# A change to a kernel

A Trainium2 kernel in Tile. Each change is traced through the code before it is run; then its result is given, and at the end why.

## The reference

~~~python
import jax, jax.numpy as jnp
from jax import lax
import numpy as np
D_MODEL = 1024
BATCH = 1
SEQ = 4096
DEPTH = 1
CHUNK = 64
Q_BLOCK = 128
EPS = 1e-6
N_HEADS_A = 8
N_KV_A = 2
HEAD_DIM = 64
ROT_DIM = HEAD_DIM // 4
ROPE_THETA = 500000.0
N_IDX_HEADS = 8
IDX_DIM = 32
IDX_ROT_DIM = IDX_DIM // 4
TOPK_MAX = 256
WIDTH_A = N_HEADS_A * HEAD_DIM
POOL_WINDOWS = (2, 4, 8, 16)
N_POOL_GROUPS = 4
POOL_GROUP_DIM = 128
WIDTH_B = N_POOL_GROUPS * POOL_GROUP_DIM
N_BRANCHES = 2
SPLIT_SIZES = (
    WIDTH_A,
    N_KV_A * HEAD_DIM,
    N_KV_A * HEAD_DIM,
    N_IDX_HEADS * IDX_DIM,
    IDX_DIM,
    N_IDX_HEADS,
    WIDTH_A,
    WIDTH_B,
    WIDTH_B,
    N_BRANCHES * D_MODEL,
)
D_IN = int(sum(SPLIT_SIZES))
SPLIT_POINTS = [int(s) for s in np.cumsum(SPLIT_SIZES)[:-1]]
kernel_name = "hybrid_dsa_pool_gated_block"
def rms_norm(t, g):
    tf = t.astype(jnp.float32)
    tf = tf * lax.rsqrt(jnp.mean(tf * tf, axis=-1, keepdims=True) + EPS)
    return (tf * g.astype(jnp.float32)).astype(t.dtype)
def rope_tables(positions, rot_dim):
    half = rot_dim // 2
    inv_freq = ROPE_THETA ** (-jnp.arange(half, dtype=jnp.float32) / half)
    ang = positions.astype(jnp.float32)[..., None] * inv_freq
    return jnp.cos(ang), jnp.sin(ang)
def apply_partial_rope(t, cos, sin):
    half = cos.shape[-1]
    tf = t.astype(jnp.float32)
    c = cos[:, :, None, :]
    s = sin[:, :, None, :]
    t1 = tf[..., :half]
    t2 = tf[..., half:2 * half]
    out = jnp.concatenate([t1 * c - t2 * s, t1 * s + t2 * c, tf[..., 2 * half:]], axis=-1)
    return out.astype(t.dtype)
def dsa_attention(q, k, v, qi, ki, wi, k_sel):
    B, S = q.shape[0], q.shape[1]
    n_blocks = S // Q_BLOCK
    rep = N_HEADS_A // N_KV_A
    key_chunk = jnp.arange(S) // CHUNK
    scale = HEAD_DIM ** -0.5
    def block(i):
        start = i * Q_BLOCK
        qb = lax.dynamic_slice_in_dim(q, start, Q_BLOCK, axis=1)
        qib = lax.dynamic_slice_in_dim(qi, start, Q_BLOCK, axis=1)
        wib = lax.dynamic_slice_in_dim(wi, start, Q_BLOCK, axis=1)
        q_chunk = (start + jnp.arange(Q_BLOCK)) // CHUNK
        allowed = key_chunk[None, :] <= q_chunk[:, None]
        logits = jnp.einsum('bqhd,bsd->bqhs', qib, ki)
        iscore = jnp.einsum('bqhs,bqh->bqs', jax.nn.relu(logits), wib).astype(jnp.float32)
        iscore = jnp.where(allowed[None], iscore, -jnp.inf)
        _, idx = lax.top_k(iscore, k_sel)
        valid = key_chunk[idx] <= q_chunk[None, :, None]
        kg = jax.vmap(lambda kb, ib: kb[ib])(k, idx)
        vg = jax.vmap(lambda vb, ib: vb[ib])(v, idx)
        qg = qb.reshape(B, Q_BLOCK, N_KV_A, rep, HEAD_DIM)
        s = jnp.einsum('bqgrd,bqkgd->bqgrk', qg, kg).astype(jnp.float32) * scale
        s = jnp.where(valid[:, :, None, None, :], s, -jnp.inf)
        p = jax.nn.softmax(s, axis=-1).astype(v.dtype)
        o = jnp.einsum('bqgrk,bqkgd->bqgrd', p, vg)
        return o.reshape(B, Q_BLOCK, N_HEADS_A * HEAD_DIM)
    out = lax.map(block, jnp.arange(n_blocks))
    return out.transpose(1, 0, 2, 3).reshape(B, S, N_HEADS_A * HEAD_DIM)
def multiscale_pool(u, pool_w, pool_scale):
    B, S = u.shape[0], u.shape[1]
    ug = u.astype(jnp.float32).reshape(B, S, N_POOL_GROUPS, POOL_GROUP_DIM)
    cs = jnp.cumsum(ug, axis=1)
    t = jnp.arange(S)
    outs = []
    for g, w in enumerate(POOL_WINDOWS):
        c = cs[:, :, g]
        lagged = jnp.pad(c, ((0, 0), (w, 0), (0, 0)))[:, :S]
        count = jnp.minimum(t + 1, w).astype(jnp.float32)[None, :, None]
        outs.append((c - lagged) / count - ug[:, :, g])
    pooled = jnp.stack(outs, axis=2).astype(u.dtype)
    mixed = jnp.einsum('bsgc,gcd->bsgd', pooled, pool_w)
    return mixed.reshape(B, S, WIDTH_B) * pool_scale
def setup_inputs(seed: int = 0) -> dict:
    key = jax.random.key(seed)
    ks = jax.random.split(key, 13)
    f32 = jnp.float32
    x = jax.random.normal(ks[0], (BATCH, SEQ, D_MODEL), f32)
    offsets = jax.random.randint(ks[1], (BATCH, 1), 0, 100000, dtype=jnp.int32)
    positions = (jnp.arange(SEQ, dtype=jnp.int32)[None, :] + offsets).astype(jnp.int32)
    norm_g = 1.0 + 0.02 * jax.random.normal(ks[2], (DEPTH, D_MODEL), f32)
    w_in = jax.random.normal(ks[3], (DEPTH, D_MODEL, D_IN), f32) * D_MODEL ** -0.5
    merge_bias = 0.02 * jax.random.normal(ks[4], (DEPTH, N_BRANCHES, D_MODEL), f32)
    q_norm_g = 1.0 + 0.02 * jax.random.normal(ks[5], (DEPTH, HEAD_DIM), f32)
    k_norm_g = 1.0 + 0.02 * jax.random.normal(ks[6], (DEPTH, HEAD_DIM), f32)
    pool_w = jax.random.normal(ks[7], (DEPTH, N_POOL_GROUPS, POOL_GROUP_DIM, POOL_GROUP_DIM), f32) * POOL_GROUP_DIM ** -0.5
    pool_scale = 1.0 + 0.1 * jax.random.normal(ks[8], (DEPTH, WIDTH_B), f32)
    w_branch_a = jax.random.normal(ks[9], (DEPTH, WIDTH_A, D_MODEL), f32) * WIDTH_A ** -0.5
    w_branch_b = jax.random.normal(ks[10], (DEPTH, WIDTH_B, D_MODEL), f32) * WIDTH_B ** -0.5
    w_out = jax.random.normal(ks[11], (DEPTH, D_MODEL, D_MODEL), f32) * D_MODEL ** -0.5
    return {"x": x, "positions": positions, "norm_g": norm_g, "w_in": w_in,
            "merge_bias": merge_bias, "q_norm_g": q_norm_g, "k_norm_g": k_norm_g,
            "pool_w": pool_w, "pool_scale": pool_scale, "w_branch_a": w_branch_a,
            "w_branch_b": w_branch_b, "w_out": w_out}
def reference(x, positions, norm_g, w_in, merge_bias, q_norm_g, k_norm_g, pool_w, pool_scale,
              w_branch_a, w_branch_b, w_out):
    B, S = x.shape[0], x.shape[1]
    k_sel = min(TOPK_MAX, S // 4)
    cos_a, sin_a = rope_tables(positions, ROT_DIM)
    cos_i, sin_i = rope_tables(positions, IDX_ROT_DIM)
    for layer in range(DEPTH):
        h = rms_norm(x, norm_g[layer])
        proj = h @ w_in[layer]
        q, k, v, qi, ki, wi, z_a, u_b, z_b, gates = jnp.split(proj, SPLIT_POINTS, axis=-1)
        q = q.reshape(B, S, N_HEADS_A, HEAD_DIM)
        k = k.reshape(B, S, N_KV_A, HEAD_DIM)
        v = v.reshape(B, S, N_KV_A, HEAD_DIM)
        q = apply_partial_rope(rms_norm(q, q_norm_g[layer]), cos_a, sin_a)
        k = apply_partial_rope(rms_norm(k, k_norm_g[layer]), cos_a, sin_a)
        qi = apply_partial_rope(qi.reshape(B, S, N_IDX_HEADS, IDX_DIM), cos_i, sin_i) * (IDX_DIM ** -0.5)
        ki = apply_partial_rope(ki[:, :, None, :], cos_i, sin_i)[:, :, 0, :]
        wi = wi * (N_IDX_HEADS ** -0.5)
        a = dsa_attention(q, k, v, qi, ki, wi, k_sel) * jax.nn.silu(z_a)
        b = multiscale_pool(u_b, pool_w[layer], pool_scale[layer]) * jax.nn.silu(z_b)
        g = jax.nn.sigmoid(gates.reshape(B, S, N_BRANCHES, D_MODEL) + merge_bias[layer])
        y = g[:, :, 0] * (a @ w_branch_a[layer]) + g[:, :, 1] * (b @ w_branch_b[layer])
        x = x + y @ w_out[layer]
    return x
_drawn_inputs = setup_inputs
def setup_inputs(seed=0):
    import zlib
    import numpy as np
    out = dict(_drawn_inputs(seed))
    spreads = {}
    factors = {'norm_g': 5.536, 'merge_bias': 8.0, 'q_norm_g': 8.0, 'k_norm_g': 8.0}
    for name, (base, spread) in spreads.items():
        noise = np.random.default_rng([zlib.crc32(name.encode()), seed]).standard_normal(out[name].shape)
        drawn = base * np.exp(spread * noise) if base else spread * noise
        out[name] = __import__('jax').numpy.asarray(drawn.astype(out[name].dtype))
    for name, factor in factors.items():
        out[name] = (out[name] * factor).astype(out[name].dtype)
    return out
~~~

## The kernel

This version passes the check below. Parts that the changes do not touch are left out, as marked.

~~~python
import math
from bisect import insort
from contextlib import ExitStack
from heapq import heappop, heappush
from statistics import NormalDist
import numpy as np
import concourse.bass as bass
import concourse.tile as tile
from concourse import mybir
F32 = mybir.dt.float32
F32R = mybir.dt.float32r
BF = mybir.dt.bfloat16
# ... lines 13 to 15 left out
OP = mybir.AluOpType
AX = mybir.AxisListType
PSUM = bass.MemoryType.PSUM
DRAM = bass.MemoryType.DRAM
S, D, P = 4096, 1024, 128
NB = S // P
KT = D // P
CH = 512
NCH = S // CH
EPS = 1e-6
C_Q, C_K, C_V, C_QI, C_KI, C_WI = 0, 512, 640, 768, 1024, 1056
C_ZA, C_U, C_ZB, C_GA, C_GB = 1064, 1576, 2088, 2600, 3624
NROW = 1064
# ... lines 29 to 36 left out
LAT = 0.1
# ... lines 38 to 40 left out
FD = 4
# ... lines 42 to 50 left out
PB = 1
SGB = 4
WR = 2
RL = 4
CHN = 4.0
RING = 9984
T_IN = 10.0
STR = 1.0
# ... lines 59 to 68 stand in the diff
    def __init__(self, ring, make):
        self.ring, self.make, self.users, self.t = ring, make, 0, None
class Step:
    def __init__(self, eng, cost, key, fn, after, use):
        self.eng, self.cost, self.key, self.fn, self.use = eng, cost, key, fn, use
        self.wait, self.then, self.ready = 0, [], 0.0
        for x in after:
            self.wait += 1
            x.then.append(self)
        for x in self.use:
            x.users += 1
class Plan:
    def __init__(self):
        self.room, self.make, self.rings, self.steps = {}, {}, {}, []
    def ring(self, name, bufs, make):
        self.room[name], self.make[name], self.rings[name] = bufs, make, []
    def new(self, name):
        return Tile_(name, self.make[name])
    def have(self, name, t=None):
        x = self.new(name)
        x.t = x.make() if t is None else t
        self.rings[name].append(x)
        return x
    def add(self, eng, cost, key, fn, after=(), new=(), use=()):
        s = Step(eng, cost, key, fn, [x for x in after if x is not None], (*new, *use))
        self.steps.append(s)
        return s
    def run(self, lat):
        ring = self.rings
        ready = {}
        busy = {}
        now, order, done, left = 0.0, 0, [], len(self.steps)
        seq = {id(s): i for i, s in enumerate(self.steps)}
        def push(s):
            insort(ready.setdefault(s.eng, []), (s.key, seq[id(s)], s.ready))
# ... lines 104 to 150 left out
class K:
    def __init__(self, tc, a):
        self.tc, self.nc, self.a = tc, tc.nc, a
        self.es = ExitStack()
        self.cp = self.es.enter_context(tc.tile_pool(name="consts", reuse_waits="tile", bufs=1))
        self.dp = self.es.enter_context(tc.tile_pool(name="scratch", bufs=1, space=DRAM))
    def consts(self):
        nc, cp, a = self.nc, self.cp, self.a
        self.esi = ExitStack()
        ci = self.ci = self.esi.enter_context(self.tc.tile_pool(name="constsi", reuse_waits="tile", bufs=1))
        self.flag = cp.tile([P, NB], F32, name="flag")
        self.es1 = ExitStack()
        c1 = self.es1.enter_context(self.tc.tile_pool(name="consts1", reuse_waits="tile", bufs=1))
# ... lines 164 to 174 left out
    def tables(self, pt):
        nc, a = self.nc, self.a
        with self.tc.tile_pool(name="prep", reuse_waits="tile", bufs=1) as sp:
            rows = sp.tile([28, P], F32, name="rows")
# ... lines 179 to 233 left out
    def mm3(self, out, lh, ll, rh, rl, kt):
        nc = self.nc
        for k in range(kt):
            nc.tensor.matmul(out, lh(k), rh(k), start=(k == 0), stop=False)
            nc.tensor.matmul(out, lh(k), rl(k), start=False, stop=False)
            nc.tensor.matmul(out, ll(k), rh(k), start=False, stop=(k == kt - 1))
    def phase1(self):
# ... lines 241 to 245 left out
        with ExitStack() as es:
            sp = es.enter_context(tc.tile_pool(name="p1", reuse_waits="tile", bufs=2))
            esx = ExitStack()
            xp = esx.enter_context(tc.tile_pool(name="p1x", reuse_waits="tile", bufs=2, side="right"))
            wp = es.enter_context(tc.tile_pool(name="p1w", reuse_waits="tile", bufs=1))
            pp = es.enter_context(tc.tile_pool(name="p1ps", reuse_waits="tile", bufs=2, space=PSUM))
            X, H, M, R, W = {}, {}, {}, {}, {}
            gn = xp.tile([P, D], F32, name="gn", bufs=1)
            def ep():
                esx.close()
                self.esr = ExitStack()
                self.early = self.esr.enter_context(tc.tile_pool(name="a2e", reuse_waits="tile", bufs=2, side="right"))
# ... lines 258 to 282 left out
            def project(t, key, c0=0, c1=None):
                if t not in M:
                    M[t] = (pp.tile([P, 1024], F32, name="ma"), pp.tile([P, 512], F32, name="mb"))
                hh, hl = H[t]
                wh, wl = W[key]
                c1 = c1 or wh.shape[2]
                m, o = {"q": (M[t][0], 0), "kv": (M[t][0], 512), "i": (M[t][1], 0)}[key]
                self.mm3(m[:, o + c0:o + c1], lambda k: hh[:, k], lambda k: hl[:, k], lambda k: wh[:, k, c0:c1],
                         lambda k: wl[:, k, c0:c1], KT)
# ... lines 292 to 335 left out
            def weights(key, c0, w):
# ... lines 337 to 340 left out
                for o in range(0, w, 128):
                    e = min(w, o + 128)
                    raw = xp.tile([P, KT, 128], F32, name="wraw", bufs=WR)
# ... lines 344 to 362 left out
            for f in range(2):
                fs = slice(f * 512, f * 512 + 512)
# ... lines 365 to 417 left out
    def on_early(self, part):
# ... lines 419 to 422 left out
        for c0 in ((C_U, C_ZB), (C_GA, C_GA + P), (C_GA + 2 * P,))[part]:
            raw = self.early.tile([P, KT, P], F32, name="wraw", bufs=2)
# ... lines 425 to 434 left out
    def split(self, pool, src, shape, name, bufs=2):
        nc = self.nc
        h = pool.tile(shape, F32R, name=name + "h", bufs=bufs)
        l = pool.tile(shape, F32R, name=name + "l", bufs=bufs)
        nc.scalar.activation(h, src, AF.Copy)
        nc.vector.tensor_tensor(l, src, h.bitcast(F32), op=OP.subtract)
        return h, l
    def guess(self, pl, new, ring, key):
# ... lines 443 to 458 left out
        m1 = 1 / math.sqrt(2 * math.pi)
        m2 = 0.5 - m1 * m1
        m3 = 2 * m1 - 1.5 * m1 + 2 * m1 ** 3
        pc = new("pd")
        def first():
            v.tensor_reduce(ks, self.qn2[:, :, 8], axis=AX.X, op=OP.add)
            v.memset(ones, 1.0 / (S * 32))
        def powers():
# ... lines 467 to 469 left out
            v.tensor_reduce(mu, a1, axis=AX.X, op=OP.add)
            v.tensor_reduce(sd, a2, axis=AX.X, op=OP.add)
            v.tensor_reduce(sk, a3, axis=AX.X, op=OP.add)
        def rest():
            v.tensor_scalar(sd, sd, 1e-20, None, op0=OP.max)
            v.reciprocal(t, sd)
            for _ in range(3):
# ... lines 477 to 483 left out
            v.scalar_tensor_tensor(self.T0, mu, m1, t, op0=OP.mult, op1=OP.add)
# ... lines 485 to 491 left out
        s = pl.add("act", 1.7, key, lambda: nc.scalar.activation(a1, self.qn2[:, :, 0:8], AF.Sqrt, scale=c), [s])
        s = pl.add("dve", 2.0, key, powers, [s])
        s = pl.add("act", 0.2, key, lambda: nc.scalar.activation(sd, sd, AF.Sqrt, scale=m2), [s])
        return pl.add("dve", 3.5, key, rest, [s])
    def phase_index(self):
        nc, tc, a = self.nc, self.tc, self.a
# ... lines 498 to 504 stand in the diff
        rp = es.enter_context(tc.tile_pool(name="a2r", reuse_waits="tile", bufs=1))
        pp = es.enter_context(tc.tile_pool(name="a2ps", reuse_waits="tile", bufs=1, space=PSUM))
        es.enter_context(tc.manual_schedule())
        pl = Plan()
        new = pl.new
        w2 = 2 * P
        hs = [P, 2, KT, P]
        for pool, rings in (
                (pp, {"ps": (2, [P, 1024], F32), "pd": (3, [P, CH], F32), "pt": (1, [P, 4, P], F32)}),
                (self.early, {"wraw": (2, [P, KT, P], F32), "wgh": (5, [P, KT, P], F32R), "wgl": (5, [P, KT, P], F32R),
                              "h00": (1, hs, F32R), "h10": (1, hs, F32R)}),
                (sp, {"h01": (1, hs, F32R), "h11": (1, hs, F32R), "qi": (2, [P, 296], F32), "q4": (2, [P, 4, 4, 32], F32),
                      "qT": (2, [P, 8, P], F32R), "rl": (RL, [P, 1024], F32), "sg": (1, [P, S], mybir.dt.float8e4),
# ... lines 518 to 525 stand in the diff
        v.memset(self.flag, 0.0)
        self.on_early(2)
        ring = rp.tile([P, RING], F32, name="ring")
        mk = [rp.tile([P, 6, 8], I32, name=f"mk{i}") for i in range(2)]
        groups = [[31], [30], [29], [28], [27], [26], [25], [24], [23], [22], [21], [19, 20],
                  [17, 18], [15, 16], [12, 13, 14], [9, 10, 11], [4, 5, 6, 7, 8], [2, 3]]
        where = {}
        for i, g in enumerate(groups):
            n = sum(P * (b + 1) for b in g)
            o = 0 if i % 2 == 0 else RING - n
            for b in g:
                where[b] = ring[:, o:o + P * (b + 1)]
# ... lines 538 to 549 left out
        for i in range(len(groups) + 1):
            t0.append(t0[-1] + span(i))
        r31 = new("qi")
        rows = slice(S - P, S)
        s0 = pl.add("dma", 0.8, -50, lambda: dma(r31.t, self.rowD[rows, C_QI:NROW]), use=[r31])
        k4, pk = new("q4"), new("pt")
        x31 = rp.tile([P, 9, 32], F32, name="si")
        s1 = pl.add("act", 0.4, -50, lambda: act.activation(
            x31, r31.t[:, 0:288].rearrange("p (h d) -> p h d", d=32), AF.Square), [s0], use=[r31])
        n1 = pl.add("dve", 0.4, -50, lambda: v.tensor_reduce(self.qn2[:, NB - 1], x31, axis=AX.X, op=OP.add), [s1])
        def spread():
            act.activation(k4.t[:, 0], bc(r31.t[:, None, 256:288], [P, 4, 32]), AF.Copy)
            act.activation(self.wi[:, NB - 1], r31.t[:, 288:296], AF.Copy)
        s2 = pl.add("act", 0.4, -50, spread, [s0], use=[r31, k4])
# ... lines 564 to 573 left out
        Q = {}
        def prep(b, key):
            q, t = new("qi"), new("qT")
            ld = pl.add("dma", 0.8, key - 10, lambda: dma(q.t[:, 0:256], self.rowD[b * P:(b + 1) * P, C_QI:C_QI + 256]),
                        use=[q])
            out = []
            for f in range(2):
# ... lines 581 to 585 left out
                def turn(q4=q4, pt=pt):
# ... lines 587 to 594 left out
        def scores(b, key, total, free):
            L = P * (b + 1)
            acc = where[b]
            t, have = Q[b]
            adds = []
            os_ = list(range(0, L, 1024))
            while os_:
                k = 3 if len(os_) == 3 else min(2, len(os_))
                some, os_ = os_[:k], os_[k:]
                prev, base = {}, {}
# ... lines 605 to 609 left out
                for h in range(8):
                    for o in some:
# ... lines 612 to 614 left out
                        def mm(ps=ps, o=o, n=n, h=h):
                            for s in range(0, n, 512):
                                e = min(n, s + 512)
                                pe.matmul(ps.t[:, s:e], t.t[:, h], self.kis[:, o + s:o + e], start=True, stop=True)
# ... lines 619 to 627 left out
        def topk(gi, key, scored):
# ... lines 629 to 632 left out
            tk = new("tk")
            nd, hi, lo, s1, s2 = (mk[gi % 2][:, i, :n] for i in range(5))
# ... lines 635 to 639 left out
            def start():
                T, A, B = one(0), two(1), two(3)
# ... lines 642 to 649 left out
            def update(i):
                T, A, B, cur, dd, z0, ss = one(0), two(1), two(3), two(5), two(7), one(11), one(12)
# ... lines 652 to 690 left out
            for i in range(7):
                ev = []
                for j, b in enumerate(g):
                    L = P * (b + 1)
                    sg = new("sg")
# ... lines 696 to 707 left out
        def finish(b, j, key, sg, tk, evals):
            L = P * (b + 1)
# ... lines 710 to 717 left out
            s0 = pl.add("dve", 0.4, key, begin, evals, use=[tk, v9])
# ... lines 719 to 735 left out
            s1 = pl.add("dve", 1.0, key, choose, pieces, use=[v9, cand, tk, sel, j9])
            out = []
            for p in range(n_p):
# ... lines 739 to 743 left out
                out.append(s)
                pl.add("dma", 1.0, key, lambda bt=bt, o=o, n=n: dma(self.biasD[b, :, o:o + n], bt.t[:, :n]), [s], use=[bt])
            return out
        ends, scored = [], {}
        for i, g in enumerate(groups):
# ... lines 749 to 757 left out
            ends.append(topk(i, t0[i + 1] - TKL, scored))
        self.dense(pl, new, rp)
        pl.run(LAT)
        es.close()
# ... lines 762 to 764 left out
    def dense(self, pl, new, rp):
        nc, a = self.nc, self.a
        v, act, pe, po, dma = nc.vector, nc.scalar, nc.tensor, nc.gpsimd, nc.sync.dma_start
        w_in = a["w_in"][0]
        w2 = 2 * P
        cols = {"u": lambda i: [(C_U + i * P, P)], "zb": lambda i: [(C_ZB + i * P, P)],
                "a": lambda i: [(C_GA + i * P, P)], "b": lambda i: [(C_GB + i * P, P)],
                "za": lambda i: [(C_ZA + i * 64, 64), (C_ZA + 256 + i * 64, 64)]}
        gates = [("a", i) for i in range(8)] + [("b", i) for i in range(8)] + [("za", i) for i in range(4)]
        sweeps = [[("u", g), ("zb", g)] + gates[3 * g:3 * g + 3] for g in range(4)] + [gates[12:16], gates[16:20]]
        halo, wm = [], []
        mr = pl.have("sgm").t.rearrange("p (g c) -> p g c", c=P)
        dma(mr, a["pool_w"][0].rearrange("g p c -> p g c"))
        for g in range(4):
            wm.append(self.split(rp, mr[:, g], [P, P], f"wm{g}", bufs=1))
# ... lines 780 to 786 stand in the diff
            u, sg, zs, x0, x1 = new("u"), new("sgm"), new("zsm"), new("s0"), new("s1")
            k = t - DEV
            def first():
                act.activation(u.t[:, 16:], pu.t[:, :w2], AF.Copy)
                act.activation(sg.t[:, :w2], pz.t[:, :w2], AF.Sigmoid)
            e0 = pl.add("pool", 0.17, k, lambda: po.tensor_copy(u.t[:, 0:16], halo[g]), [chain[g]], use=[u])
            e1 = pl.add("act", 0.62, k, first, done, use=[u, pu, pz, sg])
            def sums():
                po.tensor_copy(halo[g], u.t[:, w2:])
                cur, lo, sh = u.t, 0, 1
                for i in range(g + 1):
                    nx = (x0, x1)[i % 2].t
                    po.tensor_tensor(nx[:, lo + sh:], cur[:, lo + sh:], cur[:, lo:16 + w2 - sh], op=OP.add)
                    cur, lo, sh = nx, lo + sh, sh * 2
                if c == 0:
                    po.tensor_tensor(cur[:, 16:32], cur[:, 16:32], self.cst[:, 32 + 16 * g:48 + 16 * g], op=OP.mult)
            s = chain[g] = pl.add("pool", 0.2 + 0.69 * (g + 1), k, sums, [e0, e1], use=[u, x0] + ([x1] if g else []))
# ... lines 804 to 810 stand in the diff
            s = pl.add("pool", 0.69, k, lambda: po.tensor_tensor(pq.t, cur.t[:, 16:], ph.t.bitcast(F32), op=OP.subtract),
                       [s], use=[cur, ph, pq])
            s = pl.add("pe", 0.33, k, lambda: self.mm3(pm.t[:, :w2], lambda k: wm[g][0], lambda k: wm[g][1],
# ... lines 814 to 826 stand in the diff
            cs = slice(c * w2, (c + 1) * w2)
            if kind == "za":
                zs = new("zsm")
                s = pl.add("act", 0.36, k, lambda: act.activation(sg.t[:, :w2], pd.t[:, :w2], AF.Sigmoid), done,
                           use=[sg, pd])
                s = pl.add("dve", 0.34, k, lambda: v.tensor_tensor(zs.t, pd.t[:, :w2], sg.t[:, :w2], op=OP.mult), [s],
                           use=[sg, pd, zs])
                pl.add("dma", 0.7, k, lambda: dma(self.gD[16 + i, :, cs], zs.t), [s], use=[zs])
            else:
# ... lines 836 to 853 stand in the diff
                    o += w
            x = pl.add("dma", 2.8, t - WLD, load, use=[raw])
            h = pl.add("act", 0.95, t - WSP, lambda: act.activation(hi.t, raw.t, AF.Copy), [x], use=[raw, hi])
            l = pl.add("pool", 2.3, t - WSP, lambda: po.tensor_tensor(lo.t, raw.t, hi.t.bitcast(F32), op=OP.subtract),
                       [h], use=[raw, hi, lo])
            W[s, m] = (hi, lo, l)
# ... lines 860 to 866 stand in the diff
                    weight(s, m, kind, i, t + m * unit)
            for c in range(S // w2):
                H = []
                lds = []
                for i in range(2):
                    if s == c == 0:
                        H.append(pl.have(f"h{i}0", self.first_h[i]))
                        continue
                    h = new(f"h{i}{turn % 2}")
                    H.append(h)
                    lds.append(pl.add("dma", 5.4, t - HLD, lambda h=h, i=i, c=c: dma(
                        h.t.bitcast(F32), self.hD[i][c * 2:c * 2 + 2].rearrange("t p k n -> p t k n")), use=[h]))
                turn += 1
                pu = None
                for m, (kind, i) in enumerate(mine):
                    pd = new("pd")
                    wh, wl, have = W[s, m]
                    prev = None
                    for half in range(2):
                        def mm(half=half, pd=pd, wh=wh, wl=wl, H=H):
                            out = pd.t[:, :w2].rearrange("p (r n) -> p r n", n=P)
                            for k in range(4 * half, 4 * half + 4):
                                r1, r2 = H[0].t[:, :, k], H[1].t[:, :, k]
                                pe.matmul(out, wh.t[:, k], r1, start=(k == 0), stop=False)
                                pe.matmul(out, wh.t[:, k], r2, start=False, stop=False)
# ... lines 892 to 938 stand in the diff
            sp = es.enter_context(tc.tile_pool(name="x", reuse_waits="tile", bufs=1))
            pp = es.enter_context(tc.tile_pool(name="xps", reuse_waits="tile", bufs=1, space=PSUM))
            one = sp.tile([P, 1], F32, name="one")
            nc.vector.memset(one, 1.0)
            pc = pp.tile([1, NB], F32, name="pc")
            nc.tensor.matmul(pc, one, self.flag, start=True, stop=True)
            cnt = sp.tile([1, NB + 1], I32, name="cnt")
            tot = sp.tile([1, 1], F32, name="tot")
            nc.vector.tensor_reduce(tot, pc, axis=AX.X, op=OP.add)
            nc.vector.tensor_copy(cnt[:, 0:NB], pc)
            nc.vector.tensor_copy(cnt[:, NB:NB + 1], tot)
            total = nc.values_load(cnt[0:1, NB:NB + 1], min_val=0, max_val=S)
# ... lines 951 to 955 left out
    def exact_block(self, b):
        nc, tc, a = self.nc, self.tc, self.a
        v = nc.vector
        with ExitStack() as es:
            sp = es.enter_context(tc.tile_pool(name="xb", reuse_waits="tile", bufs=1))
            pp = es.enter_context(tc.tile_pool(name="xbps", reuse_waits="tile", bufs=1, space=PSUM))
# ... lines 962 to 969 left out
            for f in range(2):
                pt = pp.tile([P, 4, P], F32, name="pt")
# ... lines 972 to 980 left out
                key = sp.tile([P, 1024], F32, name="key")
# ... lines 982 to 1007 left out
    def phase_attention(self):
        nc, tc, a = self.nc, self.tc, self.a
        self.oD = self.dp.tile([4, P, S], F32, name="oD")
        es = ExitStack()
        sp = es.enter_context(tc.tile_pool(name="b", reuse_waits="tile", bufs=1))
        pp = es.enter_context(tc.tile_pool(name="bps", reuse_waits="tile", bufs=1, space=PSUM))
# ... lines 1014 to 1029 left out
        pl = Plan()
        new = pl.new
        for pool, rings in ((sp, shapes), (pp, banks)):
            for name, (bufs, shape, dt) in rings.items():
                pl.ring(name, bufs, lambda name=name, pool=pool, bufs=bufs, shape=shape, dt=dt: pool.tile(
                    shape, dt, name=name, bufs=bufs))
# ... lines 1036 to 1038 left out
        units = [(b, half) for b in range(NB) for half in range(2)]
        at = [0]
        for b, _ in units:
            at.append(at[-1] + b + 1)
        sp_dma = nc.sync.dma_start
        BI, Q, K_, M, BT, X = {}, {}, {}, {}, {}, {}
        def keys(b):
            rows = slice(b * P, (b + 1) * P)
            L = P * (b + 1)
# ... lines 1048 to 1050 left out
            def load():
                sp_dma(qk.t, self.rowD[rows, 0:640])
                sp_dma(vv[:, b], self.rowD[rows, C_V:C_V + 128])
            ld = pl.add("dma", 2.5, base - 8, load, new=[qk])
# ... lines 1055 to 1080 left out
        def flip(b, k0):
# ... lines 1082 to 1089 left out
            def turn():
# ... lines 1091 to 1098 left out
        def maxima(u):
            b, half = units[u]
            L = P * (b + 1)
            mf = new("mf")
            n_c = -(-L // 1024)
            base, span = (at[u - 1], at[u] - at[u - 1]) if u else (-1, 1)
            last = None
            for j in range(4):
                h = 2 * half + j % 2 + 4 * (j // 2)
                mx = new("mx")
                for c in range(n_c):
# ... lines 1110 to 1112 left out
                    def mm(ps=ps, o=o, n=n, h=h, j=j):
                        for s in range(0, n, 512):
                            e = min(n, s + 512)
                            pe.matmul(ps.t[:, s:e], Q[b][0].t[:, h], ks[:, j // 2, o + s:o + e], start=True, stop=True)
# ... lines 1117 to 1126 left out
            pm = new("st")
# ... lines 1128 to 1136 left out
        def softmax(u):
            b, half = units[u]
            qh, ql = Q[b]
            bt, turned = BT[b]
            acc, pv, prev, pvs, T, E = new("acc"), new("pv"), None, None, {}, {}
            end = at[u + 1]
            for kt in range(b + 1):
# ... lines 1144 to 1179 left out
                if p == 0:
                    prev = E[kt]
                    continue
                def add(tt=tt, p=p, r=r):
                    first = T[0].t if p == 1 else acc.t
                    if r:
                        nc.gpsimd.tensor_tensor(acc.t, first, tt.t, op=OP.add)
                    else:
                        if p == 1:
                            nc.gpsimd.tensor_copy(acc.t[:, 1], first[:, 1])
                        nc.gpsimd.tensor_tensor(acc.t[:, 0], first[:, 0], tt.t[:, 0], op=OP.add)
                prev = pl.add("pool", 2.3 if r else 1.23, i, add, [prev, E[kt], E[kt - r], E[0], E[1]],
# ... lines 1192 to 1201 left out
            s1 = pl.add("pe", 0.5, end + FD, sums, [prev], [ps], [x])
            s2 = pl.add("act", 0.27, end + FD, lambda: act.activation(sm.t, ps.t[:, 0:2], AF.Copy), [s1], [sm], [ps])
            pt, rl, r4, po = new("st"), new("rl"), new("r4"), new("st")
# ... lines 1205 to 1213 left out
            s5 = pl.add("act", 0.31, end + FD + FE, lambda: act.activation(r4.t, bc(rl.t[:, :, :, None], [P, 2, 2, 64]),
                                                                        AF.Copy), [s4], [r4], [rl])
            s6 = pl.add("pe", 0.22, end + FD + 2 * FE,
                        lambda: transpose2(po, lambda i: r4.t[:, i].rearrange("p g d -> p (g d)"), 2), [s5], [po], [r4])
            s7 = pl.add("dve", 0.34, end + FD + 2 * FE,
                        lambda: v.tensor_tensor(ov.t, po.t[:, 0:2], ov.t, op=OP.mult), [s6, evac], use=[po, ov])
            def store():
                for i in range(2):
                    sp_dma(self.oD[2 * half + i, :, b * P:(b + 1) * P], ov.t[:, i])
            pl.add("dma", 2.0, end, store, [s7], use=[ov])
# ... lines 1224 to 1230 left out
        pl.run(LAT)
        es.close()
    def half_query(self, pl, new, key, db, q2, qh, ql, f, done, transpose2):
        nc = self.nc
        pt = new("st")
        sl = slice(f * 4, f * 4 + 4)
        t = pl.add("pe", 0.43, key,
                   lambda: transpose2(pt, lambda h: q2.t[:, f * 4 + h].rearrange("p r d -> p (r d)"), 4),
                   [db], [pt], [q2])
        hi = pl.add("act", 0.48, key, lambda: nc.scalar.activation(qh.t[:, sl], pt.t, AF.Copy), [t],
                    [qh] if f == 0 else [], [pt] + ([qh] if f else []))
        lo = pl.add("dve", 0.61, key, lambda: nc.vector.tensor_tensor(ql.t[0:64, sl], pt.t[0:64],
                                                                    qh.t[0:64, sl].bitcast(F32), op=OP.subtract),
                    [hi], [ql] if f == 0 else [], [pt, qh] + ([ql] if f else []))
# ... lines 1245 to 1325 stand in the diff
    c[:, 0:12] = np.array(INV_FREQ, np.float32)
    c[:, 12:21] = np.arange(9)
    c[:, 21:30] = np.arange(9) - 1
    for g in range(4):
        w = 2 << g
        c[:, 32 + 16 * g:48 + 16 * g] = [w / min(t + 1, w) for t in range(16)]
    nd = NormalDist()
    target = 252.5
    for b in range(2, NB):
        for half in range(2):
            n = P * b + 64 * (half + 1)
# ... lines 1337 to 1339 left out
            for i, x in enumerate(v):
                c[64 * half:64 * half + 64, 96 + NB * i + b] = x
# ... lines 1342 to 1345 left out
NAMES = ("x", "positions", "norm_g", "w_in", "merge_bias", "q_norm_g", "k_norm_g", "pool_w", "pool_scale",
         "w_branch_a", "w_branch_b", "w_out")
def kernel(x, positions, norm_g, w_in, merge_bias, q_norm_g, k_norm_g, pool_w, pool_scale,
           w_branch_a, w_branch_b, w_out):
    import concourse.bacc as bacc
    from concourse.bass_utils import run_bass_kernel_spmd
    values = (x, positions, norm_g, w_in, merge_bias, q_norm_g, k_norm_g, pool_w, pool_scale,
              w_branch_a, w_branch_b, w_out)
# ... lines 1354 to 1356 left out
    a = {n: nc.dram_tensor(n, v.shape, mybir.dt.from_np(v.dtype), kind="ExternalInput").ap()
         for n, v in arrays.items()}
    a["out"] = nc.dram_tensor("out", x.shape, F32, kind="ExternalOutput").ap()
# ... lines 1360 to 1369 left out
~~~

## The check

Each version is built for the chip and then run in the instruction-level simulator with its race detector on. The run must end, and the outputs must be finite and agree with the reference within bounds. A version can fail by a data race, a semaphore race, a deadlock, NaN or inf, wrong values, a read of memory that it has not written, or a refusal by the build. The simulator fills memory that was never written with NaN and refuses most reads of bytes that still belong to an earlier tile. Tile gives a tile its slot at its first write; tiles of one tag take their slots in the order in which the code first writes them, while other ready work may be reordered; a deadlock over slots is found when the kernel is built.

## Change 1, to the kernel above

~~~diff
--- before.py
+++ after.py
@@ -59,10 +59,12 @@
 PRL = 30.0
 TKL = 30.0
 DEV = 30.0
-WLD = 40.0
-WSP = 20.0
+WLD = 150.0
+AB = 5
+YB = 16
+LDC = 10.0
+WSP = 100.0
 HLD = 20.0
-GLD = 3
 def bc(ap, shape):
     return ap.to_broadcast(shape)
 class Tile_:
@@ -498,7 +500,7 @@
         v, act, pe, po, dma = nc.vector, nc.scalar, nc.tensor, nc.gpsimd, nc.sync.dma_start
         self.biasD = self.dp.tile([NB, P, S], BF, name="biasD")
         self.gD = self.dp.tile([20, P, S], F32, name="gD")
-        self.bD = [self.dp.tile([4, P, S], F32, name=f"bD{i}") for i in range(2)]
+        self.bD = self.dp.tile([4, P, S], F32, name="bD")
         w_in = a["w_in"][0]
         es = ExitStack()
         sp = es.enter_context(tc.tile_pool(name="a2", reuse_waits="tile", bufs=1))
@@ -518,8 +520,7 @@
                       "v9": (2, [P, 9], F32), "cand": (2, [P, 32], F32), "sel": (2, [P, 4], F32), "j9": (2, [P, 9], F32),
                       "bt": (2, [P, 1024], BF), "u": (PB, [P, 16 + w2], F32), "s0": (PB, [P, 16 + w2], F32),
                       "s1": (PB, [P, 16 + w2], F32), "zsm": (3, [P, w2], F32), "sgm": (SGB, [P, CH], F32),
-                      "ph": (2, [P, w2], F32R), "pl": (2, [P, w2], F32R), "bh": (PB, [P, w2], F32R),
-                      "bl": (PB, [P, w2], F32R), "tk": (2, [P, 24, 8], F32)})):
+                      "ph": (2, [P, w2], F32R), "pl": (2, [P, w2], F32R), "tk": (2, [P, 24, 8], F32)})):
             for name, (bufs, shape, dt) in rings.items():
                 pl.ring(name, bufs, lambda name=name[:2] if name[0] == "h" else name, pool=pool, bufs=bufs, shape=shape,
                         dt=dt: pool.tile(shape, dt, name=name, bufs=bufs))
@@ -780,7 +781,6 @@
             hl = rp.tile([P, 16], F32, name=f"halo{g}")
             po.memset(hl, 0.0)
             halo.append(hl)
-        stored = {}
         chain = [None] * 4
         def pool(c, g, t, pu, pz, done):
             win = 2 << g
@@ -804,7 +804,7 @@
             m = pl.add("dve", 0.34, k, lambda: v.tensor_tensor(zs.t, pz.t[:, :w2], sg.t[:, :w2], op=OP.mult), [e1],
                        use=[pz, sg, zs])
             cur = (x0, x1)[g % 2]
-            ph, pq, pm, bh, bl = new("ph"), new("pl"), new("pd"), new("bh"), new("bl")
+            ph, pq, pm = new("ph"), new("pl"), new("pd")
             s = pl.add("dve", 0.4, k, lambda: v.scalar_tensor_tensor(
                 cur.t[:, 16:], cur.t[:, 16:], 1.0 / win, u.t[:, 16:], op0=OP.mult, op1=OP.subtract), [s], use=[cur, u])
             s = pl.add("act", 0.31, k, lambda: act.activation(ph.t, cur.t[:, 16:], AF.Copy), [s], use=[cur, ph])
@@ -814,13 +814,7 @@
                                                        lambda k: ph.t, lambda k: pq.t, 1), [s], use=[ph, pq, pm])
             s = pl.add("dve", 0.4, k, lambda: v.scalar_tensor_tensor(
                 zs.t, pm.t[:, :w2], self.col[:, 24 + g:25 + g], zs.t, op0=OP.mult, op1=OP.mult), [s, m], use=[pm, zs])
-            s = pl.add("act", 0.31, k, lambda: act.activation(bh.t, zs.t, AF.Copy), [s], use=[zs, bh])
-            s = pl.add("pool", 0.69, k, lambda: po.tensor_tensor(bl.t, zs.t, bh.t.bitcast(F32), op=OP.subtract), [s],
-                       use=[zs, bh, bl])
-            def store():
-                for i, x in enumerate((bh, bl)):
-                    dma(self.bD[i][g, :, c * w2:(c + 1) * w2], x.t.bitcast(F32))
-            stored["y", g, c] = pl.add("dma", 1.4, k, store, [s], use=[bh, bl])
+            pl.add("dma", 0.7, k, lambda: dma(self.bD[g, :, c * w2:(c + 1) * w2], zs.t), [s], use=[zs])
         def gate(c, kind, i, t, pd, done):
             sg = new("sgm")
             k = t - DEV
@@ -836,18 +830,13 @@
                 d = i + (0 if kind == "a" else 8)
                 s = pl.add("act", 0.36, k, lambda: act.activation(
                     sg.t[:, :w2], pd.t[:, :w2], AF.Sigmoid, bias=self.col[:, 8 + d:9 + d]), done, use=[sg, pd])
-                stored[d, c] = pl.add("dma", 0.7, k, lambda: dma(self.gD[d, :, cs], sg.t[:, :w2]), [s], use=[sg])
+                pl.add("dma", 0.7, k, lambda: dma(self.gD[d, :, cs], sg.t[:, :w2]), [s], use=[sg])
         W = {}
         for m, (h, l) in enumerate(self.first_w):
             W[0, m] = (pl.have("wgh", h), pl.have("wgl", l), None)
         def weight(s, m, kind, i, t):
             raw, hi, lo = new("wraw"), new("wgh"), new("wgl")
             def load():
-                if kind == "y":
-                    for q in range(2):
-                        c0 = (2 * i + q) * P
-                        dma(raw.t[:, 4 * q:4 * q + 4], a["w_branch_b"][0, :, c0:c0 + P].rearrange("(k p) c -> p k c", p=P))
-                    return
                 o = 0
                 for c0, w in cols[kind](i):
                     dma(raw.t[:, :, o:o + w], w_in[:, c0:c0 + w].rearrange("(k p) c -> p k c", p=P))
@@ -860,7 +849,6 @@
         turn = 0
         t = 0.0
         unit = 2.6
-        units = []
         for s, mine in enumerate(sweeps):
             for m, (kind, i) in enumerate(mine):
                 if s:
@@ -892,47 +880,12 @@
                                 pe.matmul(out, wl.t[:, k], r1, start=False, stop=(k == KT - 1))
                         prev = pl.add("pe", 1.29, t, mm, lds + [have, prev], use=[pd, wh, wl] + H)
                         t += unit / 2
-                    units.append(prev)
                     if kind == "u":
                         pu = (pd, prev)
                     elif kind == "zb":
                         pool(c, i, t, pu[0], pd, [pu[1], prev])
                     else:
                         gate(c, kind, i, t, pd, [prev])
-        s = len(sweeps)
-        for m in range(4):
-            weight(s, m, "y", m, t + 2 * m * unit)
-        for c in range(S // CH):
-            H, lds = [], []
-            for i in range(2):
-                h = new(f"h{i}{turn % 2}")
-                H.append(h)
-                lds.append(pl.add("dma", 5.4, t - HLD, lambda h=h, i=i, c=c: dma(
-                    h.t.rearrange("p r k n -> p (r k n)").rearrange("p (k n) -> p k n", n=CH).bitcast(F32),
-                    self.bD[i][:, :, c * CH:(c + 1) * CH].rearrange("k p n -> p k n")),
-                    [stored["y", g, 2 * c + r] for g in range(4) for r in range(2)], use=[h]))
-            turn += 1
-            for m in range(8):
-                gb, pd = new("sgm"), new("pd")
-                dst = self.gD[8 + m, :, c * CH:(c + 1) * CH]
-                ld = pl.add("dma", 1.4, t - 20, lambda gb=gb, dst=dst: dma(gb.t, dst),
-                            [stored[8 + m, 2 * c + r] for r in range(2)] + units[-GLD:][:1], use=[gb])
-                wh, wl, have = W[s, m // 2]
-                prev = None
-                for half in range(2):
-                    def mm(half=half, pd=pd, wh=wh, wl=wl, H=H, m=m):
-                        bh, bl = (h.t.rearrange("p r k n -> p (r k n)").rearrange("p (k n) -> p k n", n=CH) for h in H)
-                        for k in range(2 * half, 2 * half + 2):
-                            w = 4 * (m % 2) + k
-                            pe.matmul(pd.t, wh.t[:, w], bh[:, k], start=(k == 0), stop=False)
-                            pe.matmul(pd.t, wh.t[:, w], bl[:, k], start=False, stop=False)
-                            pe.matmul(pd.t, wl.t[:, w], bh[:, k], start=False, stop=(k == 3))
-                    prev = pl.add("pe", 1.29, t, mm, lds + [have, prev], use=[pd, wh, wl] + H)
-                    t += unit / 2
-                units.append(prev)
-                x = pl.add("dve", 0.61, t - DEV, lambda gb=gb, pd=pd: v.tensor_tensor(gb.t, pd.t, gb.t, op=OP.mult),
-                           [prev, ld], use=[gb, pd])
-                pl.add("dma", 1.4, t, lambda gb=gb, dst=dst: dma(dst, gb.t), [x], use=[gb])
     def phase_exact(self):
         nc, tc, a = self.nc, self.tc, self.a
         with ExitStack() as es:
@@ -1245,81 +1198,105 @@
         done.append(lo)
     def phase_out(self):
         nc, tc, a = self.nc, self.tc, self.a
+        v, act, pe, po, dma = nc.vector, nc.scalar, nc.tensor, nc.gpsimd, nc.sync.dma_start
         es = ExitStack()
-        sp = es.enter_context(tc.tile_pool(name="c", reuse_waits="tile", bufs=2))
         wp = es.enter_context(tc.tile_pool(name="cw", reuse_waits="tile", bufs=1))
-        pp = es.enter_context(tc.tile_pool(name="cps", reuse_waits="tile", bufs=2, space=PSUM))
-        v = nc.vector
+        sp = es.enter_context(tc.tile_pool(name="c", reuse_waits="tile", bufs=1))
+        pp = es.enter_context(tc.tile_pool(name="cps", reuse_waits="tile", bufs=1, space=PSUM))
+        es.enter_context(tc.manual_schedule())
         w2 = 2 * P
-        A, Y = {}, {}
-        def load(c):
+        pl = Plan()
+        new = pl.new
+        wo = [wp.tile([P, KT, D], F32R, name=f"wo{i}") for i in range(2)]
+        wa = [wp.tile([P, 4, D], F32R, name=f"wa{i}") for i in range(2)]
+        wb = [wp.tile([P, 4, D], F32R, name=f"wb{i}") for i in range(2)]
+        half = [P, w2]
+        for pool, rings in (
+                (sp, {"raw": (2, [P, D], F32), "o": (3, half, F32), "z": (3, half, F32), "ah": (AB, half, F32R),
+                      "al": (AB, half, F32R), "bh": (AB, half, F32R), "bl": (AB, half, F32R), "ga": (3, half, F32),
+                      "gb": (3, half, F32), "yh": (YB, half, F32R), "yl": (YB, half, F32R), "x": (2, [P, CH], F32)}),
+                (pp, {"pa": (4, [P, CH], F32), "po": (2, [P, CH], F32)})):
+            for name, (bufs, shape, dt) in rings.items():
+                pl.ring(name, bufs, lambda name=name, pool=pool, bufs=bufs, shape=shape, dt=dt: pool.tile(
+                    shape, dt, name=name, bufs=bufs))
+        def split(key, name, src, after):
+            h, l = new(name + "h"), new(name + "l")
+            s = pl.add("act", 0.31, key, lambda: act.activation(h.t, src.t, AF.Copy), after, use=[src, h])
+            return h, l, pl.add("dve", 0.34, key, lambda: v.tensor_tensor(l.t, src.t, h.t.bitcast(F32), op=OP.subtract),
+                                [s], use=[src, h, l])
+        def put(key, w, k, rows):
+            raw = new("raw")
+            def load():
+                for p0, r0, n, src in rows:
+                    dma(raw.t[p0:p0 + n], src[r0:r0 + n])
+            s = pl.add("dma", 2.8, key - 20, load, use=[raw])
+            s = pl.add("act", 0.95, key, lambda: act.activation(w[0][:, k], raw.t, AF.Copy), [s], use=[raw])
+            return pl.add("dve", 1.14, key, lambda: v.tensor_tensor(w[1][:, k], raw.t, w[0][:, k].bitcast(F32),
+                                                                  op=OP.subtract), [s], use=[raw])
+        def load(c, kk, key, branch):
             cs = slice(c * w2, (c + 1) * w2)
-            A[c] = []
-            for kk in range(4):
-                o = sp.tile([P, w2], F32, name="o", bufs=3)
-                nc.sync.dma_start(o, self.oD[kk, :, cs])
-                z = sp.tile([P, w2], F32, name="z", bufs=3)
-                nc.sync.dma_start(z, self.gD[16 + kk, :, cs])
-                v.tensor_tensor(o, o, z, op=OP.mult)
-                A[c].append(self.split(sp, o, [P, w2], "a", bufs=8))
-        wa_h = wp.tile([P, 4, D], F32R, name="wah")
-        wa_l = wp.tile([P, 4, D], F32R, name="wal")
-        wo_h = wp.tile([P, KT, D], F32R, name="woh")
-        wo_l = wp.tile([P, KT, D], F32R, name="wol")
-        def put(h, l, k, rows):
-            raw = sp.tile([P, D], F32, name="raw", bufs=4)
-            for p0, r0, n, src in rows:
-                nc.sync.dma_start(raw[p0:p0 + n], src[r0:r0 + n])
-            nc.scalar.activation(h[:, k], raw, AF.Copy)
-            v.tensor_tensor(l[:, k], raw, h[:, k].bitcast(F32), op=OP.subtract)
-        def branch(c):
+            o = new("o")
+            if branch == "b":
+                s = pl.add("dma", 0.7, key - 15, lambda: dma(o.t, self.bD[kk, :, cs]), use=[o])
+            else:
+                z = new("z")
+                s0 = pl.add("dma", 0.7, key - 15, lambda: dma(o.t, self.oD[kk, :, cs]), use=[o])
+                s1 = pl.add("dma", 0.7, key - 15, lambda: dma(z.t, self.gD[16 + kk, :, cs]), use=[z])
+                s = pl.add("dve", 0.34, key, lambda: v.tensor_tensor(o.t, o.t, z.t, op=OP.mult), [s0, s1], use=[o, z])
+            return split(key, branch, o, [s])
+        def product(n, out, l, r, after, key, use, cols):
+            s = None
+            for i in range(0, n, 4):
+                def mm(i=i):
+                    for k in range(i, i + 4):
+                        pe.matmul(out(), l(k, 0), r(k, 0), start=(k == 0), stop=False)
+                        pe.matmul(out(), l(k, 0), r(k, 1), start=False, stop=False)
+                        pe.matmul(out(), l(k, 1), r(k, 0), start=False, stop=(k == n - 1))
+                s = pl.add("pe", 12 * cols * 0.42e-3, key, mm, [s] + after[i:] if i == 0 else [s], use=use)
+            return s
+        n_c = S // w2
+        src = a["w_branch_a"][0]
+        wa_s = [put(0, wa, k, [(0, k * 64, 64, src), (64, 256 + k * 64, 64, src)]) for k in range(4)]
+        wb_s = [put(1, wb, k, [(0, k * P, P, a["w_branch_b"][0])]) for k in range(4)]
+        wo_s = [put(8, wo, k, [(0, k * P, P, a["w_out"][0])]) for k in range(KT)]
+        T = 41.3
+        s1 = None
+        for c in range(n_c):
             cs = slice(c * w2, (c + 1) * w2)
-            Y[c] = []
+            X = {b: [load(c, kk, c * T - LDC, b) for kk in range(4)] for b in "ab"}
+            Y = []
             for m in range(8):
-                ga = sp.tile([P, w2], F32, name="ga", bufs=3)
-                nc.sync.dma_start(ga, self.gD[m, :, cs])
-                yb = sp.tile([P, w2], F32, name="yb", bufs=3)
-                nc.sync.dma_start(yb, self.gD[8 + m, :, cs])
+                key = c * T + m * T / 8
                 ms = slice(m * P, (m + 1) * P)
-                pa = pp.tile([P, w2], F32, name="pa", bufs=4)
-                self.mm3(pa, lambda k: wa_h[:, k, ms], lambda k: wa_l[:, k, ms], lambda k: A[c][k][0],
-                         lambda k: A[c][k][1], 4)
-                v.tensor_tensor(ga, pa, ga, op=OP.mult)
-                nc.gpsimd.tensor_tensor(ga, ga, yb, op=OP.add)
-                Y[c].append(self.split(sp, ga, [P, w2], "y", bufs=17))
-                yield
-        def project(c):
-            for t in range(2):
+                out = []
+                for b, d, w, ready in (("a", m, wa, wa_s), ("b", 8 + m, wb, wb_s)):
+                    g, pa = new("g" + b), new("pa")
+                    s0 = pl.add("dma", 0.7, key - 15, lambda g=g, d=d: dma(g.t, self.gD[d, :, cs]), use=[g])
+                    x = X[b]
+                    s1 = product(4, lambda pa=pa: pa.t[:, :w2], lambda k, i, w=w, ms=ms: w[i][:, k, ms],
+                                 lambda k, i, x=x: x[k][i].t, ready + [y[2] for y in x] + [s1], key,
+                                 [pa] + [h for y in x for h in y[:2]], w2)
+                    out.append((g, pl.add("dve", 0.34, key, lambda g=g, pa=pa: v.tensor_tensor(
+                        g.t, pa.t[:, :w2], g.t, op=OP.mult), [s0, s1], use=[g, pa])))
+                (ga, s0), (gb, s1) = out
+                s = pl.add("pool", 0.62, key, lambda ga=ga, gb=gb: po.tensor_tensor(ga.t, ga.t, gb.t, op=OP.add), [s0, s1],
+                           use=[ga, gb])
+                Y.append(split(key, "y", ga, [s]))
+            for i in range(4):
+                t, f = divmod(i, 2)
+                key = (c + 1) * T + (i + 0.3) * T / 4
                 rows = slice(c * w2 + t * P, c * w2 + (t + 1) * P)
-                for f in range(2):
-                    fs = slice(f * 512, f * 512 + 512)
-                    x = sp.tile([P, 512], F32, name="x", bufs=3)
-                    nc.sync.dma_start(x, a["x"][0, rows, fs])
-                    po = pp.tile([P, 512], F32, name="po")
-                    ts = slice(t * P, (t + 1) * P)
-                    self.mm3(po, lambda k: Y[c][k][0][:, ts], lambda k: Y[c][k][1][:, ts], lambda k: wo_h[:, k, fs],
-                             lambda k: wo_l[:, k, fs], KT)
-                    v.tensor_tensor(x, po, x, op=OP.add)
-                    nc.sync.dma_start(a["out"][0, rows, fs], x)
-                    yield
-        n_c = S // w2
-        for kk in range(4):
-            src = a["w_branch_a"][0]
-            put(wa_h, wa_l, kk, [(0, kk * 64, 64, src), (64, 256 + kk * 64, 64, src)])
-        load(0)
-        for _ in branch(0):
-            pass
-        load(1)
-        for k in range(KT):
-            put(wo_h, wo_l, k, [(0, k * P, P, a["w_out"][0])])
-        for c in range(n_c):
-            b = branch(c + 1) if c + 1 < n_c else iter(())
-            if c + 2 < n_c:
-                load(c + 2)
-            next(b, None)
-            for _ in project(c):
-                next(b, None)
-                next(b, None)
+                fs = slice(f * CH, (f + 1) * CH)
+                ts = slice(t * P, (t + 1) * P)
+                x, p = new("x"), new("po")
+                s0 = pl.add("dma", 1.4, key - 15, lambda x=x, rows=rows, fs=fs: dma(x.t, a["x"][0, rows, fs]), use=[x])
+                s2 = product(KT, lambda p=p: p.t, lambda k, i, ts=ts, Y=Y: Y[k][i].t[:, ts],
+                             lambda k, i, fs=fs: wo[i][:, k, fs], wo_s + [y[2] for y in Y], key,
+                             [p] + [h for y in Y for h in y[:2]], CH)
+                s = pl.add("dve", 0.61, key, lambda x=x, p=p: v.tensor_tensor(x.t, p.t, x.t, op=OP.add), [s0, s2],
+                           use=[x, p])
+                pl.add("dma", 1.4, key, lambda x=x, rows=rows, fs=fs: dma(a["out"][0, rows, fs], x.t), [s], use=[x])
+        pl.run(LAT)
         es.close()
 def cst_array():
     c = np.zeros((P, 100 + 8 * NB), np.float32)
~~~

### Trace

1. Hunks in order.
 - Constants: `WLD` 40→150, `WSP` 20→100; new `AB`, `YB`, `LDC`; `GLD` gone.
 - `self.bD` becomes one DRAM tile [4, P, S]; rings `bh` and `bl` leave the index phase.
 - `stored` goes, and `pool` now stores `zs` (F32) straight into `self.bD[g]`.
 - `gate` no longer records its stores; `weight` loses the "y" branch.
 - The "y" sweep of `dense` (w_branch_b product, `gb` multiply, write-back to gD[8+m]) is removed, with `units`.
 - `phase_out` is rewritten as a `Plan`: weights `wo`, `wa`, `wb`; SBUF rings raw, o, z, ah, al, bh, bl, ga, gb, yh, yl, x; PSUM rings pa(4) and po(2); steps per chunk c of 256 columns, 16 chunks.

2. Store of b. `pl.add("dma", 0.7, k, lambda: dma(self.bD[g, :, c * w2:(c + 1) * w2], zs.t), [s], use=[zs])`. The names g, c and zs are locals of `pool(c, g, ...)`, a fresh scope at each call. For c=0, g=0 it writes columns 0:256; for c=15, g=3 it writes 3840:4096. `s` is the DVE product with `pool_scale`, the last writer of `zs`. All four groups and sixteen chunks are written, 64 stores. The only printed reader is `load(..., "b")` with kk 0..3 and the same columns, in a later phase, through a DRAM tile whose accesses Tile tracks. The data agrees.

3. Removed waits. `stored["y", ...]`, `stored[d, c]` and `units[-GLD:]` guarded reads inside `dense` only; those reads are gone with them. gD[8..15] now keeps the plain sigmoid, and the new phase multiplies it by the b product itself. `zs` still has its three slots, each held one step longer, until the DMA has read it.

4. Weight keys. Could `WSP` 100 starve `wgh` (5 slots)? A sweep of 5 kinds lasts 16·5·2.6 = 208 units, so sweep 1's weights get keys 108, 110.6 and so on for splits, and the keys remain ascending from sweep to sweep. A split that finds no slot waits for sweep 0's last product on that weight, which needs none of sweep 1's weights. How the run loop treats an unplaceable step is in lines left out. No cycle appears in the printed dependencies.

5. Space of `phase_out`, bytes per partition. wo: 2·8·1024·4 = 65536. wa and wb: 2·4·1024·4 = 32768 each. Sum 131072. raw 8192; o 3072; z 3072; ah, al, bh, bl 5·1024 each = 20480; ga and gb 6144; yh and yl 32768; x 4096. Sum 77824. Together 208896, against about 212992 usable (224 KiB less 16 KiB of descriptor scratch, in the Trainium skill's SBUF page). That leaves about 4,000 for the pool `consts`. The printed parts there are `flag`, 128, and a constant array of 356 columns, 1424 if it lives in that pool. The rest is left out. An identity of 512 bytes would also fit. The total stays open but plausible. PSUM: 4 + 2 banks of 8.

6. Slots. Y of chunk c needs 8 yh; chunk c+1 needs 8 more; `YB` = 16 holds both, and chunk c+2 waits for the projections of c, whose inputs are complete by then. `ah`: 4 tiles of chunk 0, then a fifth for chunk 1; further ones wait for the products of chunk 0. Those need all X["b"] of chunk 0, whose o tiles come earlier by key or sequence than chunk 1's. o tiles of chunk 1 stuck waiting on `ah` therefore do not hold up chunk 0. `pa`: each is freed by its DVE multiply, which needs only `g`. No cycle.

7. Product. `[s] + after[i:] if i == 0 else [s]` parses as a conditional over the whole sum: the first quartet takes every dependency, later quartets only the previous one. For n=8: i=0 issues k 0..3 with start at k=0; i=4 issues k 4..7 and stops at k=7 on the last matmul. Each call owns its bank, since a `po` or `pa` tile is a whole bank, so a start flag clears no other group. `out`, `l`, `r`, `n` are parameters of this call, and `mm` binds i. Moving operand widths 256 and 512 stay within a bank. The operands are all F32R.

8. Weight layout. wa rows: partitions 0:64 from k·64, 64:128 from 256+k·64, matching the za columns and the halves of oD. wb row k·P matches group k. GpSimd touches only ga and gb in SBUF, so no PSUM rule is met.

9. Closures in the main loop. `Plan.add` only builds a `Step` and appends it; its `fn` cannot run before `pl.run(LAT)`, which stands after the `for c` loop. Every name a lambda does not bind must then still have its meaning. Going through them:
 - The DVE multiply binds g, pa; the pool add binds ga, gb; product lambdas bind pa, w, ms, x, p, ts, fs, Y; the DVE add binds x, p; x load and out store bind x, rows, fs. Good.
 - `load(c, kk, key, branch)`, `split` and `put` use their own locals. Good.
 - `s0 = pl.add("dma", 0.7, key - 15, lambda g=g, d=d: dma(g.t, self.gD[d, :, cs]), use=[g])` binds g and d but not `cs`.

10. Whose `cs` is that? The `cs` inside `load` is local to that function. The one seen here is `phase_out`'s own, reassigned by `cs = slice(c * w2, (c + 1) * w2)` at each c, and read when the lambda is called. For c=0 at planning it is 0:256; for c=7, 1792:2048; for c=15, 3840:4096. When the steps run the loop has ended, so the name holds slice(3840, 4096) for all 256 gate loads. Nothing after the loop body resets it.

11. Consequence. Tokens 0..3839 receive y = g0[t']·(a·Wa) + g1[t']·(b·Wb) with gates of tokens 3840 + (t mod 256). The shape is [P, 256] either way, so the DMA is legal; the bytes were written by `gate` for c=15, so the memory check does not object, and they are read through a DRAM tile whose accesses Tile tracks, so the race detector does not either. Gates are sigmoids of projections of an input scaled by `norm_g` about 5.5, so they lie spread over 0 to 1; swapping them between tokens moves y by the order of itself. Fifteen of sixteen chunks are wrong and finite.

12. Weighing. The unbound `cs` is certain under every schedule and yields finite, wrong outputs. The one thing that could come before it is a build refusal for space, if the constants, printed and unprinted together, exceed about 4,000 bytes; the printed parts do not suggest that. A slot deadlock finds no support in steps 4 and 6. The forecast is that the build and run end and the comparison with the reference fails.

Verdict before the run: it gives wrong values (chance of passing: 3 in 100).

### Result

The version gave wrong values.

~~~text
output 0 (1, 4096, 1024): relative error 8.865e-01 (under 2e-2 is asked for); farthest at (0, 117, 877): 37.02941131591797 for -61.224891662597656
~~~

## Trying a fix

Step 10 found it. Token 117, channel 877, where 37.03 stands for -61.22, lies in chunk 0, yet its gates come from columns 3840:4096 because `cs` is read late. The 8.865e-01 fits fifteen of sixteen chunks exchanging gates. The gate-load lambda needs its own `cs`.

~~~diff
--- before.py
+++ after.py
@@ -1272,5 +1272,5 @@
                 for b, d, w, ready in (("a", m, wa, wa_s), ("b", 8 + m, wb, wb_s)):
                     g, pa = new("g" + b), new("pa")
-                    s0 = pl.add("dma", 0.7, key - 15, lambda g=g, d=d: dma(g.t, self.gD[d, :, cs]), use=[g])
+                    s0 = pl.add("dma", 0.7, key - 15, lambda g=g, d=d, cs=cs: dma(g.t, self.gD[d, :, cs]), use=[g])
                     x = X[b]
                     s1 = product(4, lambda pa=pa: pa.t[:, :w2], lambda k, i, w=w, ms=ms: w[i][:, k, ms],
~~~

The default argument fixes the slice when the step is planned, so each of the 256 gate loads reads its own chunk. Shapes, steps, slots and space stay as they were in a version that built and ran to its end. The other printed lambdas already bind what the loops change. A second numerical fault under the large error is possible, but the size of that error is about what exchanged sigmoid gates alone would give. Chance of passing: 95 in 100.

The patched version passed the check.

The pass confirms the cause and that nothing else kept this version from passing the check; the patched version was not run on a chip. The patch adds no dependency and gives up no part of the change, which stays as written apart from that line.

## Why change 1 failed

The rule is Python's late binding of closures: a lambda looks up an enclosing variable when it is called, and `pl.add` only stores it until `pl.run(LAT)`. The old `phase_out` issued each gate load as the loop ran, with a `cs` local to each `branch(c)` generator, so the address was current. A chip would compute the same wrong output, since the wrong addresses are in the program.

The trace in hindsight. The forecast was right, and for the real cause. Steps 9 and 10 decided it, by going through the names that the deferred lambdas of the main loop bind.

Step 3 is false in "each held one step longer". After the `pool_scale` product, `zs` was formerly used by two more steps, the `bh` copy and the `bl` subtract; now one DMA uses it.

The space total of 208896 bytes in step 5 recounts correctly. It was left open because constants are unprinted, and the runs settle that the build found room. They also settle the question of slots in steps 4 and 6, which rested partly on the lines of `Plan.run` that are left out.

To carry over. When code that issued instructions directly inside a loop is moved into deferred steps, list the names that each deferred lambda or inner function reads from outside. Check that any name that may be rebound before the call, slices such as `cs` included, has its value fixed when the step is made, for example by a default argument or as a local of a call that does not rebind it.
